# S5 state-space mixer, GLU and MLP block with adaptive normalization

A Trainium2 kernel in Tile, and a series of changes to it. Each change is traced through the code, then its result is given.

The kernel runs one adaptive-norm block over 256 tokens of width 2048: an S5 layer of 128 groups of 16 channels, then a GLU and an MLP. In the S5 phase, `Plan.add` records tasks with an engine, a planned duration, a priority, predecessors and the slot rings they take and give, and the instructions are emitted under `tc.manual_schedule()`. Each `xz[q]` holds x and ctx for 32 groups and is normalized and modulated in place; VectorE builds `e` tables, TensorE transposes them and forms chunk inputs in `v_mm`, VectorE scans them in `step_op`, and `out_mm`, `gelu` and `z_tr` write the result over the ctx part of `xz`. The later phases split weights from three `raw` slots into F32R high and low parts for TensorE. The framework inserts the semaphores between engines and hands out tile slots.

## The kernel

This version passes the check below. Parts that the changes do not touch are left out, as marked.

~~~python
import math
from contextlib import ExitStack
import concourse.bass as bass
import concourse.tile as tile
from concourse import mybir
from concourse._compat import with_exitstack
F32 = mybir.dt.float32
F32R = mybir.dt.float32r
AF = mybir.ActivationFunctionType
ALU = mybir.AluOpType
PSUM = bass.MemoryType.PSUM
D = 2048
T = 256
G = 128
H = 16
P = 64
L = 8
C = T // L
HID = 4 * D
KT = D // 128
NQ = 4
GQ = G // NQ
BQ = GQ // 8
EPS = 1e-6
RAWBUFS = 3
UNITS = (6, 6, 4)
PI = math.pi
MAGIC = 12582912.0
SIN_LIM = 3.1415925
TWO_PI = (6.28125, 1.9350051879882812e-3, 3.019915981956753e-7)
class Done(Exception):
    pass
class Plan:
    def __init__(self, start):
        self.free = dict(start)
        self.tasks = []
        self.rings = {}
    def ring(self, name, slots):
        self.rings[name] = ([], sorted(slots), [])
    def add(self, eng, dur, fn, after=(), prio=0, take=(), give=(), lag=0.25):
        t = dict(eng=eng, dur=dur, fn=fn, prio=prio, take=take, give=give, lag=lag, n=len(self.tasks), ready=0.0, kids=[], wait=0)
        for a in after:
            p, l = a if isinstance(a, tuple) else (a, None)
            if l is None:
                l = (0.0 if eng == "PE" else 0.13) if p["eng"] == eng and eng != "SP" else p["lag"]
            p["kids"].append((t, l))
            t["wait"] += 1
        for r in take:
            self.rings[r][2].append(t)
        self.tasks.append(t)
        return t
    def run(self, verbose=None, dry=False):
        cand = {e: [] for e in self.free}
        for t in self.tasks:
# ... lines 55 to 91 left out
def body(tc, nc, I, O, dbg=None):
    ctx = ExitStack()
    with ctx:
        _body(ctx, tc, nc, I, O, dbg or {})
def _body(ctx, tc, nc, I, O, dbg):
    V, S, A, PE, GP = nc.vector, nc.sync, nc.scalar, nc.tensor, nc.gpsimd
    ctx.enter_context(tc.manual_schedule())
    def tt(eng, out, a, b, op):
        eng.tensor_tensor(out=out, in0=a, in1=b, op=op)
    mark = dbg.get("mark", lambda l: None)
    def act(out, in_, f=AF.Copy, **kw):
        A.activation(out=out, in_=in_, func=f, **kw)
    const = ctx.enter_context(tc.tile_pool(name="const", bufs=1))
    rawp = ctx.enter_context(tc.tile_pool(name="raw", bufs=1))
    RB = RAWBUFS
    ident = const.tile([128, 128], F32, name="ident")
    selh = const.tile([128, 128], F32, name="selh")
    m8 = const.tile([128, 8], F32, name="m8")
    sel4 = const.tile([128, 4], F32, name="sel4")
    cst = const.tile([128, 2 * KT + 30], F32, name="cst")
    epst = const.tile([128, 1], F32, name="epst")
    bcol = const.tile([128, 3, 16], F32, name="bcol")
    evg = const.tile([128, 512], F32, name="evg")
    shc = const.tile([128, 4, 4], F32, name="shc")
    w1, w2 = I["w1"], I["w2"]
    items = []
    for q in range(NQ):
        for i in range(KT // 2):
            items.append((("a", q, i), I["wa"][q, i], [128, 2, 2, 512]))
    def kitem(kind, kt):
        return (("k", kind, kt), I["wk"][kt * 128:(kt + 1) * 128, (kind - 2) * D:(kind - 1) * D], [128, D])
    for kind in (3, 2):
# ... lines 124 to 144 left out
    def load_to(n):
        while nload[0] < min(n, len(items)):
            key, src, shape = items[nload[0]]
            t = rawp.tile([128, 2048], F32, tag="raw", bufs=RB, name="raw")
# ... lines 149 to 157 left out
    def take(key):
        load_to(order[key] + 1)
        return loaded.pop(key)
    def done(key):
        load_to(order[key] + 1 + RB)
    pzt = ExitStack()
    zt = pzt.enter_context(tc.tile_pool(name="zt", bufs=1, side="right"))
    xz = [zt.tile([128, 2048], F32, name=f"xz{q}") for q in range(NQ)]
    NB = G // 8
    unit_of, first_of = [], []
    for n, nb in enumerate(UNITS):
        first_of.append(len(unit_of))
        unit_of += [n] * nb
    GUM = max(UNITS) * 8
    p1 = ExitStack()
    with p1:
        sb = p1.enter_context(tc.tile_pool(name="s5", bufs=1))
        pp = p1.enter_context(tc.tile_pool(name="ps5", bufs=1, space=PSUM))
        def pst(tag, bufs, name=None):
            return pp.tile([128, 512], F32, tag=tag, bufs=bufs, name=name or tag)
        Qr = sb.tile([128, NB, L, 8], F32, name="Qr")
        Qi = sb.tile([128, NB, L, 8], F32, name="Qi")
        Pr = sb.tile([128, NB, L, 8], F32, name="Pr")
        Pn = sb.tile([128, NB, L, 8], F32, name="Pn")
        ARS = sb.tile([128, 5, 2, 2, G], F32, name="ARS")
        rb = sb.tile([128, 3, G], F32, name="rb")
        rs = sb.tile([128, 64], F32, name="rs")
        dd = sb.tile([64, 32, H], F32, name="dd")
# ... lines 186 to 188 left out
        def load_bc(n, b):
            bct[n, b] = sb.tile([128, 2, 8, H], F32, tag="bc" + n, bufs=2, name="bc" + n)
            S.dma_start(bct[n, b].rearrange("p r g h -> p r (g h)"), I["bc"][b, 0 if n == "b" else 1])
        pre = ExitStack()
        sq = pre.enter_context(tc.tile_pool(name="pre", bufs=1))
        are = sq.tile([128, G], F32, name="are")
        aim = sq.tile([128, G], F32, name="aim")
        ldt = sq.tile([128, G], F32, name="ldt")
        cc = sq.tile([128, KT, 2], F32, name="cc")
        m16 = sq.tile([64, H], F32, name="m16")
        dcol = sq.tile([64, 32], F32, name="dcol")
        selr = sq.tile([128, 128], F32, name="selr")
        sels = sq.tile([128, 32], F32, name="sels")
# ... lines 202 to 204 left out
        S.dma_start(cc, I["cond"])
        S.dma_start(sels, I["sels"])
        for q in range(NQ):
            S.dma_start(xz[q].rearrange("p (g i c) -> p g i c", g=GQ, i=2), I["xs"][:, q * GQ:(q + 1) * GQ])
        for n in "bsc":
            load_bc(n, 0)
        S.dma_start(ident, I["ident"])
        S.dma_start(selr, I["selr"])
        load_to(RB)
        for dst, src in ((m8, "m8"), (selh, "selh"), (rb, "rb"), (m16, "m16"), (dcol, "dcol"), (bcol, "bcol"), (sel4, "sel4")):
            S.dma_start(dst, I[src])
        V.memset(cst, 0.0)
        V.memset(epst, EPS)
        def tmp(name, shape=None):
            return sq.tile(shape or [128, G], F32, name=name)
# ... lines 220 to 240 left out
        for q in range(NQ):
            for b in range(BQ):
                s2 = sq.tile([128, 512], F32, tag="s2", bufs=6, name="s2")
# ... lines 244 to 257 left out
        def g8(a):
            return a.rearrange("p (b g) -> p b g", g=8)
        V.tensor_scalar(out=pr[:, :, 0], in0=g8(nre), scalar1=1.0, scalar2=None, op0=ALU.add)
        V.tensor_copy(pi[:, :, 0], g8(li))
        def cmul(eng, o, a, b, conj=False):
            n = o[0].shape
            t = cm[eng][:, :, 0] if len(n) == 3 else cm[eng][:, :, :n[2]]
            tt(eng, o[0], a[0], b[0], ALU.mult)
            tt(eng, t, a[1], b[1], ALU.mult)
            tt(eng, o[0], o[0], t, ALU.add if conj else ALU.subtract)
            tt(eng, o[1], a[1], b[0], ALU.mult)
            tt(eng, t, a[0], b[1], ALU.mult)
            tt(eng, o[1], o[1], t, ALU.subtract if conj else ALU.add)
        def at(z, j):
            return z[0][:, :, j], z[1][:, :, j]
        def span(z, i, j):
            return z[0][:, :, i:j], z[1][:, :, i:j]
        def rept(z, j, n):
            return tuple(w[:, :, j:j + 1].to_broadcast([128, NB, n, 8]) for w in z)
# ... lines 277 to 290 left out
        V.tensor_tensor(out=t0, in0=li, in1=are, op=ALU.mult)
        V.tensor_tensor(out=t1, in0=nre, in1=aim, op=ALU.mult)
        V.tensor_tensor(out=t0, in0=t1, in1=t0, op=ALU.subtract)
        V.tensor_tensor(out=qi[:, :, 0], in0=g8(t0), in1=g8(den), op=ALU.mult)
        cmul(V, at(q_, 1), at(q_, 0), at(p_, 0), True)
        cmul(V, span(q_, 2, 4), span(q_, 0, 2), rept(p_, 1, 2), True)
        cmul(V, span(q_, 4, 8), span(q_, 0, 4), rept(p_, 3, 4), True)
        for dst, src in ((Qr, qr), (Qi, qi)):
            act(dst[0:64], src[0:64, :, ::-1])
            act(dst[64:128], src[64:128])
        sr = sq.tile([128, 64], F32, name="sr")
        V.tensor_reduce(out=sr, in_=ssum.rearrange("p (a b) -> p b a", a=8), axis=mybir.AxisListType.X, op=ALU.add)
        sr2 = pst("tr", 2, "sr2")
        PE.matmul(sr2[:, :64], selr, sr, start=True, stop=True)
        act(rs, sr2[:, :64], AF.Sqrt, scale=1.0 / D, bias=epst)
        sqr = [tmp(f"sq{n}") for n in range(3)]
        for m in range(5):
            ar, ai = ARS[:, m, 0], ARS[:, m, 1]
# ... lines 309 to 325 left out
        lp_ = p1.enter_context(tc.tile_pool(name="lp", bufs=1))
        wk = p1.enter_context(tc.tile_pool(name="wk", bufs=1))
        drp = p1.enter_context(tc.tile_pool(name="drp", bufs=1, space=bass.MemoryType.DRAM))
        sk = wk.tile([128, L, 4, H], F32, name="sk")
        cbd = [wk.tile([128, 8, 2, 32], F32, name=f"cbd{n}") for n in range(2)]
# ... lines 331 to 340 left out
        def dve(n):
            return (n * 1.04 + 66) / 1e3
        PR = dict(ada=1, T=2, st=3, V=1, W=2, om=0, E=10, D=5, D0=30, gate=0, sums="Pool", spsum="Pool")
        PR.update(dbg.get("pr", {}))
        SE = V if PR["sums"] == "DVE" else GP
        SPE = V if PR["spsum"] == "DVE" else GP
# ... lines 347 to 352 left out
        vect = {}
        def a_mm(q, i):
            mark(f"ada a{q} {i}")
            w = take(("a", q, i))
            if i == 0:
                adab["a"] = pst("ada", 1)
            for e in range(2):
                kt = 2 * i + e
                for j in range(4):
                    PE.matmul(adab["a"][32 * j:32 * j + 32, :256], cst[:, 2 * kt:2 * kt + 32],
                              w[:, e, j // 2, (j % 2) * 256:(j % 2) * 256 + 256], start=(kt == 0), stop=(kt == KT - 1))
        def k_mm(kind, kt):
            mark(f"ada k{kind} {kt}")
            w = take(("k", kind, kt))
            if kt == 0:
                adab["k"] = pst("ada", 1)
            for j in range(4):
                PE.matmul(adab["k"][32 * j:32 * j + 32, :], cst[:, 2 * kt:2 * kt + 32], w[:, j * 512:(j + 1) * 512],
                          start=(kt == 0), stop=(kt == KT - 1))
        def vec_ev(q):
            mark(f"vec {q}")
            adab["ev"] = sb.tile([128, 256], F32, tag="ev", bufs=1, name="ev")
            act(adab["ev"], adab["a"][:, :256])
        def vec_tr(q):
            mark(f"vec {q}")
            adab["vp"] = pst("ada", 1, "vp")
            for k in range(2):
                PE.transpose(adab["vp"][:, k * 128:k * 128 + 128], adab["ev"][:, k * 128:k * 128 + 128], ident)
        def vec_mask(q):
            mark(f"vec {q}")
            adab["r2"] = r2 = sb.tile([128, 2, 2, 2, 2, 8], F32, tag="r2", bufs=1, name="r2")
            tv = adab["vp"][:, :256].rearrange("p (c k j i) -> p k i j c", c=2, k=2, j=2)
            for k in range(2):
                for i2 in range(2):
                    V.tensor_tensor(out=r2[:, k, i2], in0=tv[:, k, i2].unsqueeze(3).to_broadcast([128, 2, 2, 8]),
                                    in1=m8.unsqueeze(1).unsqueeze(1).to_broadcast([128, 2, 2, 8]), op=ALU.mult)
        def vec_sel(q):
            mark(f"vec {q}")
            PE.matmul(adab["vp"][:, 256:384], selh, adab["r2"].rearrange("p k i j c g -> p (k i j c g)"), start=True, stop=True)
        def vec_fin(q):
            mark(f"vec {q}")
            vec = sb.tile([128, 2, GQ, 2], F32, tag="vec", bufs=2, name="vec")
            ov = adab["vp"][:, 256:384].rearrange("p (k i g) -> p k g i", k=2, i=2)
            bq = rb[:, :, q * GQ:(q + 1) * GQ].unsqueeze(3)
            for k in range(2):
                V.tensor_tensor(out=vec[:, k], in0=ov[:, k], in1=bq[:, k].to_broadcast([128, GQ, 2]), op=ALU.add)
            V.scalar_tensor_tensor(out=vec[:, 1], in0=vec[:, 1], scalar=1.0,
                                   in1=bq[:, 2].to_broadcast([128, GQ, 2]), op0=ALU.add, op1=ALU.mult)
            vecs[q] = vec
        def row_ev():
            mark("row")
            act(evg, adab["k"])
        def col_mm():
            mark("col")
            adab["cp"] = pst("ada", 1, "cp")
            for m in range(4):
                PE.matmul(adab["cp"][:, m * 4:m * 4 + 4], evg[:, m * 128:(m + 1) * 128], sel4, start=True, stop=True)
        def col_fin():
            mark("col")
            V.tensor_tensor(out=shc.rearrange("p m j -> p (m j)"), in0=adab["cp"][:, :16], in1=bcol[:, 0], op=ALU.add)
        last = None
        for n, key in enumerate(queue):
            if n < nbg[0]:
                continue
            deps = [rawt[n]] if n in rawt else []
            if key[0] == "a":
                _, q, i = key
                last = add("PE", 1.0, lambda q=q, i=i: a_mm(q, i), deps + ([last] if i and last else []), prio=PR["ada"], take=("ada",) if i == 0 else (), give=("raw",))
                if i == KT // 2 - 1:
                    t = add("ACT", 0.35, lambda q=q: vec_ev(q), [last], prio=0, take=("ev",), give=("ada",))
                    t = add("PE", 0.3, lambda q=q: vec_tr(q), [t], prio=0, take=("ada",), give=("ev",))
                    t = add("DVE", 0.6, lambda q=q: vec_mask(q), [t], prio=0)
                    t = add("PE", 0.2, lambda q=q: vec_sel(q), [t], prio=0)
                    vect[q] = add("DVE", 0.5, lambda q=q: vec_fin(q), [t], prio=0, give=("ada",))
            else:
                _, kind, kt = key
                last = add("PE", 0.95, lambda k=kind, kt=kt: k_mm(k, kt), deps + ([last] if kt else []), prio=PR["ada"], take=("ada",) if kt == 0 else (), give=("raw",))
                if kt == KT - 1:
                    t = add("ACT", 0.5, row_ev, [last], give=("ada",))
                    if kind == 3:
                        t = add("PE", 0.7, col_mm, [t], take=("ada",))
                        add("DVE", 0.1, col_fin, [t], give=("ada",))
        ut = {}
        def xn_blk(b):
            mark(f"xn {b}")
            x = xz[b // BQ].rearrange("p (g c) -> p g c", g=GQ)[:, (b % BQ) * 8:(b % BQ) * 8 + 8]
            tt(GP, x, x, rs.unsqueeze(1).to_broadcast([128, 8, 64]), ALU.mult)
        def u_blk(b, eng):
            mark(f"u {b}")
            q, g0 = b // BQ, (b % BQ) * 8
            x = xz[q].rearrange("p (a c) -> p a c", c=C)[:, 2 * g0:2 * g0 + 16]
            for k, op in ((1, ALU.mult), (0, ALU.add)):
                v = vecs[q][:, k].rearrange("p g i -> p (g i)")[:, 2 * g0:2 * g0 + 16].unsqueeze(2).to_broadcast([128, 16, C])
                tt(eng, x, x, v, op)
        for b in range(NB):
            t = add("Pool", 1.13, lambda b=b: xn_blk(b), prio=3 + b)
            on_v = b < 2
            ut[b] = add("DVE" if on_v else "Pool", 1.2 if on_v else 2.3, lambda b=b, e=V if on_v else GP: u_blk(b, e), [t, vect[b // BQ]],
                        prio=0 if on_v else 2 + b)
        est, ett, bcl = {}, {}, {}
        for b in range(1, NB):
            for n in "bsc":
                bcl[n, b] = add("SP", 0.6, lambda n=n, b=b: load_bc(n, b), prio=0, take=("bc" + n,), lag=2.0)
        def e_sums(b):
            mark(f"E {b}")
            Bv = bct.pop(("b", b))
            s1 = ew.tile([128, L, 8], F32, tag="s1e", bufs=2, name="s1e")
            tt(SE, s1, Qr[:, b], Qi[:, b], ALU.add)
            s2 = ew.tile([128, 2, 8, H], F32, tag="s2e", bufs=1, name="s2e")
            tt(SE, s2[:, 0], Bv[:, 0], Bv[:, 1], ALU.add)
            tt(SE, s2[:, 1], Bv[:, 0], Bv[:, 1], ALU.subtract)
            est[b] = Bv, s1, s2
        def c_diag(b):
            mark(f"cbd {b}")
            Cv = bct.pop(("s", b))
            act(cbd[b % 2][0:64, :, :, 0:H], Cv[0:64].rearrange("p r g h -> p g r h"))
            act(cbd[b % 2][64:128, :, :, H:], Cv[64:128].rearrange("p r g h -> p g r h"))
        def e_op(b, hf, k):
            mark(f"E {b}{hf}")
            Bv, s1, s2 = est[b]
            hs = slice(hf * 4, hf * 4 + 4)
            n = [128, 4, L, H]
            if k == 0:
                est[b, hf] = (ew.tile([128, 4, L, H], F32, tag="k1e", bufs=1, name="k1"),
                              ew.tile([128, 2, 4, L, H], F32, tag="e", bufs=2, name="e"))
            k1, e = est[b, hf]
            if k < 3:
                o, p, c = ((k1, s1, Bv[:, 0]), (e[:, 1], Qr[:, b], s2[:, 0]), (e[:, 0], Qi[:, b], s2[:, 1]))[k]
                tt(V, o, p[:, :, hs].rearrange("p t g -> p g t").unsqueeze(3).to_broadcast(n), c[:, hs].unsqueeze(2).to_broadcast(n), ALU.mult)
            else:
                tt(V, e[:, k - 3], k1, e[:, k - 3], ALU.subtract)
        def e_tr(b, hf, r):
            mark(f"T {b}{hf}")
            e = est[b, hf][1]
            est["ps"] = pst("tr", 2)
            for gi in range(4):
                PE.transpose(est["ps"][:, gi * 128:(gi + 1) * 128], e[:, r, gi].rearrange("p s h -> p (s h)"), ident)
            est["ps", b, hf, r] = est["ps"]
        def e_ev(b, hf, r):
            mark(f"T {b}{hf}")
            if r == 0:
                ett[b, hf] = ew.tile([128, 4, 2, 128], F32, tag="et", bufs=2, name="et")
            act(ett[b, hf][:, :, r, :], est.pop(("ps", b, hf, r)).rearrange("p (g c) -> p g c", g=4))
        def strip(b, hf):
            mark(f"strip {b}{hf}")
            e = est[b, hf][1]
            est["st", b, hf] = st = pst("st", 2)
            for j in range(4):
                for r in range(2):
                    PE.matmul(st[32 * j:32 * j + 32, :128], cbd[b % 2][:, hf * 4 + j, r], e[:, r, j].rearrange("p s h -> p (s h)"),
                              start=(r == 0), stop=(r == 1))
        def strip_ev(b, hf):
            mark(f"strip {b}{hf}")
            lp = 2 * (b % 2) + hf
            act(sk[:, :, lp], est.pop(("st", b, hf))[:, :128].rearrange("p (s h) -> p s h", h=H))
        wst, wdt = {}, {}
        def w_tr(b2, hs):
            mark(f"W {b2}")
            wst["ps", b2, hs] = ps = pst("st", 2, "wps")
            for si in range(4):
                s = hs * 4 + si
                PE.transpose(ps[:64, si * 128:si * 128 + 128], sk[:, s].rearrange("p l h -> p (l h)"), ident)
        def w_view(b2, hs):
            return wst["ps", b2, hs][:64].rearrange("p (s j f h) -> p f j s h", s=4, j=4, f=2)
        def w_ev(b2, hs):
            mark(f"W {b2}")
            v = w_view(b2, hs)
            if hs == 0:
                wst[b2] = W = wk.tile([64, 4, 15, H], F32, tag="W", bufs=1, name="W")
                act(W[:, :, 14:10:-1], v[:, 0])
                act(W[:, :, 7:3:-1], v[:, 1])
            else:
                W = wst[b2]
                act(W[:, :, 10:7:-1], v[:, 0, :, 0:3])
                act(W[:, :, 3::-1], v[:, 1])
        def w_diag(b2):
            mark(f"W {b2}")
            W = wst[b2]
            V.tensor_tensor(out=W[:, :, 7], in0=w_view(b2, 1)[:, 0, :, 3], in1=W[:, :, 7], op=ALU.add)
            V.tensor_tensor(out=W[:, :, 7], in0=dd[:, b2 * 4:b2 * 4 + 4], in1=W[:, :, 7], op=ALU.add)
        def w_out(b2):
            mark(f"W {b2}")
            wdt[b2] = wd = drp.tile([H, 16, 240], F32, tag="wd", bufs=8, name="wd")
            for lp in range(4):
                S.dma_start(wd[:, lp * 4:lp * 4 + 4], wst[b2][16 * lp:16 * lp + 16].rearrange("p j t h -> p j (t h)"))
        itab = {}
        def load_it(b2):
            mark(f"it {b2}")
            itab[b2] = it = lp_.tile([128, 16, 128], F32, tag="it", bufs=1, name="it")
            for s in range(L):
                S.dma_start(it[16 * s:16 * s + 16], wdt[b2][:, :, (7 - s) * H:(7 - s) * H + 128])
        vst = {}
        def views(un):
            return tuple(w[:, :C * 16 * UNITS[un]].rearrange("p (k r g) -> p k r g", k=C, r=2) for w in vst[un])
        def v_mm(b, hf):
            mark(f"V {b}{hf}")
            q = b // BQ
            u = xz[q].rearrange("p (g i c) -> p g i c", g=GQ, i=2)
            et = ett.pop((b, hf))
            vst["ps", b, hf] = ps = pst("v", 2)
            pv = ps.rearrange("p (g r k) -> p g r k", g=4, r=2)
            for gi in range(4):
                ug = u[:, (b % BQ) * 8 + hf * 4 + gi]
                for d, uu in ((0, ug[:, ::-1, :]), (1, ug[:, ::-1, ::-1])):
                    for r in range(2):
                        PE.matmul(pv[64 * d:64 * d + 64, gi, r, :], et[:, gi, r, 64 * d:64 * d + 64], uu, start=True, stop=True)
        def v_ev(b, hf):
            mark(f"V {b}{hf}")
            un = unit_of[b]
            if b == first_of[un] and hf == 0:
                vst[un] = (lp_.tile([128, C * 2 * GUM], F32, tag="ctx", bufs=1, name="ctx"),
                           lp_.tile([128, C * 2 * GUM], F32, tag="lat", bufs=2, name="lat"))
            cx, lt = views(un)
            pv = vst.pop(("ps", b, hf)).rearrange("p (g r k) -> p k r g", g=4, r=2)
            gu = (b - first_of[un]) * 8 + hf * 4
            act(cx[:, :, :, gu:gu + 4], pv[:, 0:32])
            act(lt[:, 1:, :, gu:gu + 4], pv[:, 32:63])
        def step_op(un, k, n, m, prev, cur, out):
# ... lines 571 to 573 left out
            if k == 0:
                vst["t"] = wk.tile([128, 4 * 4 * GUM], F32, tag="t", bufs=1, name="t")
# ... lines 576 to 583 left out
            else:
                V.tensor_tensor(out=out, in0=cur, in1=tv[:, :, 1, ::-1], op=ALU.add)
        def steps(un, n, m, sel, t, last=False):
            gu = UNITS[un] * 8
            for k in range(3):
                give = (("t",) if k == 2 else ()) + (("ctx",) if last and k == 2 else ())
                t = [add("DVE", dve(n * gu * (4 if k == 0 else 2)), lambda k=k: step_op(un, k, n, m, *sel()), t, prio=0, give=give, take=('t',) if k == 0 else (), lag=0.13)]
            return t
        dst_, dtab, spt, yb = {}, {}, {}, {}
        def d_sums(b):
            mark(f"D {b}")
            Cv = bct.pop(("c", b))
            s1 = wk.tile([128, L, 8], F32, tag="s1d", bufs=1, name="s1d")
            tt(SE, s1, Pr[:, b], Pn[:, b], ALU.subtract)
            s2 = wk.tile([128, 2, 8, H], F32, tag="s2d", bufs=1, name="s2d")
            tt(SE, s2[:, 0], Cv[:, 0], Cv[:, 1], ALU.add)
            tt(SE, s2[:, 1], Cv[:, 1], Cv[:, 0], ALU.subtract)
            dst_[b] = Cv, s1, s2
        def d_op(b, hf, f):
            mark(f"D {b}{hf}")
            Cv, s1, s2 = dst_[b]
            hs = slice(hf * 4, hf * 4 + 4)
            n = [128, L, 4, H]
            if f == 0:
                dtab[b, hf] = wk.tile([128, 3, L, 4, H], F32, tag="dx", bufs=4, name="dx")
            p, c = ((s1, Cv[:, 0]), (Pn[:, b], s2[:, 0]), (Pr[:, b], s2[:, 1]))[f]
            tt(V, dtab[b, hf][:, f], p[:, :, hs].unsqueeze(3).to_broadcast(n), c[:, hs].unsqueeze(1).to_broadcast(n), ALU.mult)
        def sp_copy(b):
            mark(f"sp {b}")
            un = unit_of[b]
            lt = views(un)[1]
            gu = (b - first_of[un]) * 8
            spt[b] = sp = lp_.tile([128, 3, 8, C], F32, tag="sp", bufs=2, name="sp")
            act(sp[0:64, 0:2], lt[0:64, :, :, gu:gu + 8].rearrange("p c r g -> p r g c"))
            act(sp[64:128, 0:2], lt[64:128, ::-1, :, gu:gu + 8].rearrange("p c r g -> p r g c"))
        def sp_sum(b):
            mark(f"sp {b}")
            tt(SPE, spt[b][:, 2], spt[b][:, 0], spt[b][:, 1], ALU.add)
        def out_mm(b):
            mark(f"out {b}")
            b2, w = divmod(b, 2)
            sp, it = spt.pop(b), itab[b2]
            if w == 0:
                yb[b2] = pst("yv", 1, "y")
            u = xz[b // BQ].rearrange("p (g i c) -> p g i c", g=GQ, i=2)
            yv = yb[b2][:, 256 * w:256 * w + 256].rearrange("p (t e h) -> p t e h", e=2, h=H)
            for gi in range(8):
                j, e = divmod(gi, 2)
                o = yv[32 * j:32 * j + 32, :, e, :]
                dx = dtab[b, gi // 4]
                PE.matmul(o, u[:, (b % BQ) * 8 + gi, 0, :], it[:, w * 8 + gi, :].rearrange("p (t h) -> p t h", h=H), start=True, stop=False)
                for f, k in ((0, 2), (1, 0), (2, 1)):
                    PE.matmul(o, sp[:, k, gi, :], dx[:, f, :, gi % 4, :], start=False, stop=(f == 2))
        def gelu(b2):
            mark(f"z {b2}")
            yb["z", b2] = wk.tile([128, 512], F32, tag="z", bufs=1, name="z")
            act(yb["z", b2], yb[b2], AF.Gelu_apprx_tanh)
        def z_tr(b2):
            mark(f"z {b2}")
            u = xz[b2 // 2].rearrange("p (g i c) -> p g i c", g=GQ, i=2)
            V.transpose(out=u[:, (b2 % 2) * 16:(b2 % 2) * 16 + 16, 1, :], in_=yb["z", b2].rearrange("p (t c) -> p t c", c=32))
        epl = ExitStack()
        ew = epl.enter_context(tc.tile_pool(name="ew", bufs=1))
        itt, evt = {}, {}
        for b in range(NB):
            un = unit_of[b]
            gate = [evt["lat", un - 2]] if PR["gate"] and un > 1 and b == first_of[un] else []
            on_v = PR["sums"] == "DVE"
            esum = add(PR["sums"], 0.55 if on_v else 1.1, lambda b=b: e_sums(b), ([bcl["b", b]] if b else []) + gate, prio=1, take=("s1e", "s2e"))
            cb = add("ACT", 0.6, lambda b=b: c_diag(b), [bcl["s", b]] if b else [], prio=1, take=("cbd",), give=("bcs",))
            for hf in range(2):
                p = PR["E"]
                o = [add("DVE", 0.6, lambda b=b, h=hf: e_op(b, h, 0), [esum], prio=p, take=("k1", "e"))]
                for k in (1, 2):
                    o.append(add("DVE", 0.6, lambda b=b, h=hf, k=k: e_op(b, h, k), [(o[-1], 0.0)], prio=p))
                o.append(add("DVE", 0.6, lambda b=b, h=hf: e_op(b, h, 3), [(o[0], 0.13), (o[2], 0.13)], prio=p))
                o.append(add("DVE", 0.6, lambda b=b, h=hf: e_op(b, h, 4), [(o[3], 0.0), (o[1], 0.13)], prio=p, give=("k1",) + (("s1e", "s2e", "bcb") if hf else ())))
                tps, evs = [], []
                for r in range(2):
                    tps.append(add("PE", 0.45, lambda b=b, h=hf, r=r: e_tr(b, h, r), [o[3 + r]] + tps, prio=PR["T"], take=("tr",)))
                    evs.append(add("ACT", 0.52, lambda b=b, h=hf, r=r: e_ev(b, h, r), [tps[r]] + [(x, 0.0) for x in evs], prio=0,
                                   take=("et",) if r == 0 else (), give=("tr",)))
                sm = add("PE", 0.55, lambda b=b, h=hf: strip(b, h), [o[4], cb] + tps, prio=PR["st"], take=("st",), give=("e",) + (("cbd",) if hf else ()))
                lp = 2 * (b % 2) + hf
                sv = add("ACT", 0.25, lambda b=b, h=hf: strip_ev(b, h), [sm] + ([(evt["sk"], 0.0)] if lp else []), prio=1, give=("st",), take=("sk",) if lp == 0 else ())
                evt["sk"] = sv
                vm = add("PE", 1.2, lambda b=b, h=hf: v_mm(b, h), [evs[1], ut[b]] + ([evt["vm"]] if "vm" in evt else []), prio=PR["V"], take=("v",), give=("et",))
                evt["vm"] = vm
                un = unit_of[b]
                first = b == first_of[un] and hf == 0
                evt["v"] = add("ACT", 0.9, lambda b=b, h=hf: v_ev(b, h), [vm] + ([] if first or "v" not in evt else [(evt["v"], 0.0)]), prio=0,
                               take=("ctx", "lat") if first else (), give=("v",))
            if b % 2 == 1:
                b2 = b // 2
                wt = [add("PE", 0.45, lambda b2=b2: w_tr(b2, 0), [sv], prio=PR["W"], take=("st",))]
                wt.append(add("PE", 0.45, lambda b2=b2: w_tr(b2, 1), [wt[0]], prio=PR["W"], take=("st",), give=("sk",)))
                we = [add("ACT", 0.8, lambda b2=b2: w_ev(b2, 0), [wt[0]], prio=1, take=("W",), give=("st",))]
                we.append(add("ACT", 0.8, lambda b2=b2: w_ev(b2, 1), [wt[1], (we[0], 0.0)], prio=1))
                wg = add("DVE", 0.3, lambda b2=b2: w_diag(b2), we, prio=1, give=("st",))
                wo = add("SP", 2.2, lambda b2=b2: w_out(b2), [wg], prio=1, lag=2.0, give=("W",))
                itt[b2] = add("SP", 4.5, lambda b2=b2: load_it(b2), [wo], prio=1, take=("it",), lag=2.0)
            if b == first_of[un] + UNITS[un] - 1:
                t = [evt["v"]]
                for m in range(5):
                    lo, st = (1 << m) - 1, 2 << m
                    total = 16 >> m
                    n = min(total, 4)
                    for i in range(0, total, n):
                        def sel(un=un, m=m, a=lo + i * st, e=lo + i * st + (n - 1) * st + 1, st=st):
                            cx, lt = views(un)
                            cur = cx[:, a + (1 << m):e + (1 << m):st]
                            return cx[:, a:e:st], cur, lt[:, 0:1] if m == 4 else cur
                        t = steps(un, n, m, sel, t, m == 4)
                for k in range(1, C):
                    def sel(un=un, k=k):
                        lt = views(un)[1]
                        return lt[:, k - 1:k], lt[:, k:k + 1], lt[:, k:k + 1]
                    t = steps(un, 1, 0, sel, t)
                evt["lat", un] = t[0]
        for b in range(NB):
            un, b2 = unit_of[b], b // 2
            ds = add(PR["sums"], 0.55 if on_v else 1.1, lambda b=b: d_sums(b), [bcl["c", b]] if b else [], prio=1, take=("sd",))
            do = []
            for hf in range(2):
                for f in range(3):
                    do.append(add("DVE", 0.6, lambda b=b, h=hf, f=f: d_op(b, h, f), [ds] + [(x, 0.0) for x in do[-1:]],
                                  prio=(PR["D0"] if b < 2 else PR["D"]), take=("dx",) if f == 0 else (), give=("sd", "bcc") if hf == 1 and f == 2 else ()))
            sc = add("ACT", 1.1, lambda b=b: sp_copy(b), [evt["lat", un]], prio=0, take=("sp",), give=("lat",) if b == first_of[un] + UNITS[un] - 1 else ())
            ss = add(PR["spsum"], 0.34 if PR["spsum"] == "DVE" else 0.65, lambda b=b: sp_sum(b), [sc], prio=0)
            om = add("PE", 2.6, lambda b=b: out_mm(b), [do[-1], ss, itt[b2]] + ([evt["om"]] if "om" in evt else []), prio=PR["om"],
                     take=("yv",) if b % 2 == 0 else (), give=("dx", "dx", "sp") + (("it",) if b % 2 else ()))
            evt["om"] = om
            if b % 2:
# ... lines 717 to 727 left out
    keep = ctx.enter_context(tc.tile_pool(name="keep", bufs=1, reuse_waits="tile"))
    whl = ctx.enter_context(tc.tile_pool(name="whl", bufs=1, reuse_waits="tile"))
    xn = [keep.tile([128, D], F32, name=f"xn{t}") for t in range(2)]
    G2 = keep.tile([128, D], F32, name="G2")
    sc2 = keep.tile([128, 4, 4], F32, name="sc2")
    ones = keep.tile([128, 128], F32, name="ones")
    st = keep.tile([128, 2, 16], F32, name="st")
    rsd = keep.tile([128, 2, 4], F32, name="rsd")
    V.memset(ones, 1.0)
    def split(key, lo_eng=V):
        mark(f"split {key[0]}")
        w = take(key)
        hi = whl.tile([128, 2048], F32R, tag="hi", bufs=2, name="hi")
        lo = whl.tile([128, 2048], F32R, tag="lo", bufs=2, name="lo")
        w = w if len(w.shape) == 2 else (w.rearrange("p a b -> p (a b)") if len(w.shape) == 3 else w.rearrange("p a b c -> p (a b c)"))
        act(hi, w)
        tt(lo_eng, lo, w, hi.bitcast(F32), ALU.subtract)
        done(key)
        return hi, lo
    def ahead(keys, split=split):
        nxt = split(keys[0])
        for n in range(len(keys)):
            cur, nxt = nxt, split(keys[n + 1]) if n + 1 < len(keys) else None
            yield keys[n], cur
    def acc_item(key, acc):
        mark("acc")
        kt = key[2]
        w = take(key)
        if kt == 0:
            V.tensor_scalar(out=acc, in0=w, scalar1=cst[:, 0:1], scalar2=None, op0=ALU.mult)
        else:
            V.scalar_tensor_tensor(out=acc, in0=w, scalar=cst[:, 2 * kt:2 * kt + 1], in1=acc, op0=ALU.mult, op1=ALU.add)
        done(key)
    def rstd(t, dst, n):
        V.tensor_reduce(out=dst, in_=st[:, t, 0:n], axis=mybir.AxisListType.X, op=ALU.add)
        act(dst, dst, AF.Sqrt, scale=1.0 / D, bias=epst)
        V.reciprocal(out=dst, in_=dst)
    p2 = ExitStack()
    with p2:
        gl = p2.enter_context(tc.tile_pool(name="glu", bufs=1, reuse_waits="tile"))
        pg = p2.enter_context(tc.tile_pool(name="psg", bufs=1, space=PSUM, reuse_waits="tile"))
        zh = gl.tile([128, KT, T], F32R, name="zh")
        zl = gl.tile([128, KT, T], F32R, name="zl")
        yg = [gl.tile([128, D], F32, name=f"yg{t}") for t in range(2)]
        G1 = gl.tile([128, D], F32, name="G1")
        acc = gl.tile([128, D], F32, name="acc")
        mark("zsplit")
        for q in range(NQ):
            z = xz[q].rearrange("p (g i c) -> p g i c", g=GQ, i=2)[:, :, 1, :]
            h_ = zh[:, q * BQ:(q + 1) * BQ].rearrange("p b (t c) -> p (b t) c", c=32)
            l_ = zl[:, q * BQ:(q + 1) * BQ].rearrange("p b (t c) -> p (b t) c", c=32)
            act(h_, z)
            V.tensor_tensor(out=l_, in0=z, in1=h_.bitcast(F32), op=ALU.subtract)
        for t in range(2):
            S.dma_start(xn[t], I["xn"][t])
        def gate(dst, kind, rows):
            for j in range(4):
                sl = slice(j * 512, (j + 1) * 512)
                bg_ = gl.tile([128, 2, 512], F32, tag="bg", bufs=1, name="bg")
                S.dma_start(bg_, I["gate"][kind][:, sl].unsqueeze(0).to_broadcast([128, 2, 512]))
                ps = pg.tile([128, 512], F32, tag=f"gl{j}", bufs=2, name="gps")
                rows(ps, j, sl)
                V.tensor_tensor(out=dst[:, sl], in0=ps, in1=bg_[:, 0], op=ALU.add)
                V.tensor_tensor(out=dst[:, sl], in0=dst[:, sl], in1=bg_[:, 1], op=ALU.mult)
        gs = ahead([("g", ps, i) for ps in range(4) for i in range(KT // 2)])
        for ps in range(4):
            bank = [pg.tile([128, 512], F32, tag=f"gl{k}", bufs=2, name=f"gl{k}") for k in range(4)]
# ... lines 795 to 818 left out
            for t in range(2):
                sg = gl.tile([128, 512], F32, tag="sg", bufs=2, name="sg")
# ... lines 821 to 827 left out
        h2pool = h2p.enter_context(tc.tile_pool(name="h2", bufs=1, side="right", reuse_waits="tile"))
        h2h = h2pool.tile([128, KT, T], F32R, name="h2h")
        h2l = h2pool.tile([128, KT, T], F32R, name="h2l")
        cp = pg.tile([128, 512], F32, tag="gl0", bufs=2, name="cp")
# ... lines 832 to 844 left out
        for kt in range(KT):
            j, m = divmod(kt, 4)
            tp = pg.tile([128, 512], F32, tag=f"gl{1 + kt % 3}", bufs=2, name="tp")
            for t in range(2):
                PE.transpose(tp[:, t * 128:t * 128 + 128], yg[t][:, kt * 128:kt * 128 + 128], ident)
            hf = gl.tile([128, T], F32, tag="hf", bufs=2, name="hf")
# ... lines 851 to 853 left out
    pz = ctx.enter_context(tc.tile_pool(name="psm", bufs=1, space=PSUM, reuse_waits="tile"))
    ml = ctx.enter_context(tc.tile_pool(name="mlp", bufs=1, reuse_waits="tile"))
    hid = ml.tile([128, HID // 128, T], F32, name="hid")
    pacc = ExitStack()
    with pacc:
        pa = pacc.enter_context(tc.tile_pool(name="pacc", bufs=1, reuse_waits="tile"))
        acc = pa.tile([128, D], F32, name="acc2")
        for (_, nt), (hi, lo) in ahead([("1", n) for n in range(HID // 128)]):
            mark("mlp1")
            hi, lo = (a.rearrange("p (k n) -> p k n", k=KT) for a in (hi, lo))
            ps = pz.tile([128, 512], F32, tag="m1", bufs=3, name="m1")[:, :T]
# ... lines 865 to 868 left out
            r = pa.tile([128, T], F32, tag="r", bufs=2, name="r")
# ... lines 870 to 874 left out
        for j in range(4):
            sl = slice(j * 512, (j + 1) * 512)
            bg_ = pa.tile([128, 2, 512], F32, tag="bg", bufs=1, name="bg2")
            S.dma_start(bg_, I["gate"][1][:, sl].unsqueeze(0).to_broadcast([128, 2, 512]))
            ps = pz.tile([128, 512], F32, tag="m1", bufs=3, name="gps2")
# ... lines 880 to 883 left out
    mo = ctx.enter_context(tc.tile_pool(name="mo", bufs=1, reuse_waits="tile"))
    og = [mo.tile([128, D], F32, name=f"og{t}") for t in range(2)]
    def w2_item(nh, i):
        w = split(("2", nh, i))
        hh = mo.tile([128, 2, T], F32R, tag="hh", bufs=2, name="hh")
        hl = mo.tile([128, 2, T], F32R, tag="hl", bufs=2, name="hl")
        act(hh, hid[:, 2 * i:2 * i + 2])
        V.tensor_tensor(out=hl, in0=hid[:, 2 * i:2 * i + 2], in1=hh.bitcast(F32), op=ALU.subtract)
        return w + (hh, hl)
    ws = ahead([(nh, i) for nh in range(2) for i in range(HID // 256)], lambda k: w2_item(*k))
    for nh in range(2):
        bank = [pz.tile([128, 512], F32, tag=f"o{k}", bufs=1, name=f"o{k}") for k in range(4)]
# ... lines 896 to 906 left out
        for t in range(2):
            for k in range(2):
                sl = slice(nh * 1024 + k * 512, nh * 1024 + k * 512 + 512)
                n = nh * 2 + k
                jk = mo.tile([128, 512], F32, tag="jk", bufs=2, name="jk")
# ... lines 912 to 921 left out
def layout(inp):
    import numpy as np
    f = {k: np.asarray(v) for k, v in inp.items()}
    ca = np.ascontiguousarray
    def sg(a):
        return a[0].reshape(C, L, G, H).transpose(1, 3, 2, 0).reshape(128, G, C)
    o = {}
    o["xs"] = ca(np.stack([sg(f["x"]), sg(f["ctx"])], axis=2))
    o["a_re"] = ca(f["s5_a_re"][0].transpose(0, 2, 1).reshape(128, G))
    o["a_im"] = ca(f["s5_a_im"][0].transpose(0, 2, 1).reshape(128, G))
    o["log_dt"] = ca(np.repeat(f["s5_log_dt"][0], P, axis=0))
    br, bi = (f[k][0].transpose(0, 2, 1, 3).reshape(128, G, H) for k in ("s5_b_re", "s5_b_im"))
    cr, ci = (f[k][0].transpose(0, 3, 1, 2).reshape(128, G, H) for k in ("s5_c_re", "s5_c_im"))
    o["bc"] = ca(np.stack([br, bi, cr, ci], axis=1).reshape(128, 2, 2, 16, 8 * H).transpose(3, 1, 0, 2, 4))
    o["cond"] = ca(np.stack([f["c"][0].reshape(KT, 128).T, f["c_ctx"].reshape(KT, 128).T], axis=2))
    d = f["s5_d"][0].reshape(8, 4, 4, H).transpose(1, 3, 0, 2)
    o["dcol"] = ca(d.reshape(64, 32))
    bm = f["b_mod"][0].reshape(6, D)
    rb = np.stack([bm[0], bm[1], f["norm_mix_pre"][0]], axis=0).reshape(3, G, H).transpose(2, 0, 1)
    o["rb"] = ca(np.tile(rb, (L, 1, 1)))
# ... lines 942 to 960 left out
def unlayout(o):
    import numpy as np
    return np.ascontiguousarray(o.reshape(2, 4, C, D).transpose(2, 0, 1, 3).reshape(1, T, D))
def kernel(**inputs):
# ... lines 965 to 969 left out
    I = {k: nc.dram_tensor(k, a.shape, mybir.dt.from_np(a.dtype), kind="ExternalInput").ap() for k, a in arrays.items()}
    O = {"out": nc.dram_tensor("out_0_dram", (2, 128, D), F32, kind="ExternalOutput").ap()}
# ... lines 972 to 976 left out
~~~

## The check

Each version is built for the chip and then run in the instruction-level simulator with its race detector on. The run must end, and the outputs must be finite and agree with the reference within bounds. A version can fail by a data race (a PSUM bank conflict among them), a semaphore race, a deadlock, NaN or inf, wrong values, a read of memory that it has not written, or a refusal by the build. The simulator fills memory that was never written with NaN and refuses most reads of bytes that still belong to an earlier tile. Tile gives a tile its slot at its first write; tiles of one tag take their slots in the order in which the code first writes them, while other ready work may be reordered; a deadlock over slots is found when the kernel is built.

## Change 1, to the kernel above

~~~diff
--- before.py
+++ after.py
@@ -163,6 +163,7 @@
     pzt = ExitStack()
     zt = pzt.enter_context(tc.tile_pool(name="zt", bufs=1, side="right"))
     xz = [zt.tile([128, 2048], F32, name=f"xz{q}") for q in range(NQ)]
+    xv = [t.rearrange("p (i g c) -> p i g c", i=2, c=C) for t in xz]
     NB = G // 8
     unit_of, first_of = [], []
     for n, nb in enumerate(UNITS):
@@ -298,11 +299,13 @@
         for dst, src in ((Qr, qr), (Qi, qi)):
             act(dst[0:64], src[0:64, :, ::-1])
             act(dst[64:128], src[64:128])
-        sr = sq.tile([128, 64], F32, name="sr")
-        V.tensor_reduce(out=sr, in_=ssum.rearrange("p (a b) -> p b a", a=8), axis=mybir.AxisListType.X, op=ALU.add)
-        sr2 = pst("tr", 2, "sr2")
-        PE.matmul(sr2[:, :64], selr, sr, start=True, stop=True)
-        act(rs, sr2[:, :64], AF.Sqrt, scale=1.0 / D, bias=epst)
+        sr = sq.tile([128, C], F32, name="sr")
+        V.tensor_reduce(out=sr, in_=ssum.rearrange("p (a b) -> p b a", b=C), axis=mybir.AxisListType.X, op=ALU.add)
+        sr2 = [pst("tr", 2, "sr2") for i in range(2)]
+        for i in range(2):
+            PE.matmul(sr2[i][:, :C], selr[64 * i:64 * i + 64], sr[64 * i:64 * i + 64], start=True, stop=True)
+        for i in range(2):
+            act(rs[:, C * i:C * i + C], sr2[i][:, :C], AF.Sqrt, scale=1.0 / D, bias=epst)
         sqr = [tmp(f"sq{n}") for n in range(3)]
         for m in range(5):
             ar, ai = ARS[:, m, 0], ARS[:, m, 1]
@@ -435,14 +438,14 @@
         ut = {}
         def xn_blk(b):
             mark(f"xn {b}")
-            x = xz[b // BQ].rearrange("p (g c) -> p g c", g=GQ)[:, (b % BQ) * 8:(b % BQ) * 8 + 8]
-            tt(GP, x, x, rs.unsqueeze(1).to_broadcast([128, 8, 64]), ALU.mult)
+            x = xv[b // BQ][:, :, (b % BQ) * 8:(b % BQ) * 8 + 8]
+            tt(GP, x, x, rs.rearrange("p (i c) -> p i c", i=2).unsqueeze(2).to_broadcast([128, 2, 8, C]), ALU.mult)
         def u_blk(b, eng):
             mark(f"u {b}")
             q, g0 = b // BQ, (b % BQ) * 8
-            x = xz[q].rearrange("p (a c) -> p a c", c=C)[:, 2 * g0:2 * g0 + 16]
+            x = xv[q][:, :, g0:g0 + 8]
             for k, op in ((1, ALU.mult), (0, ALU.add)):
-                v = vecs[q][:, k].rearrange("p g i -> p (g i)")[:, 2 * g0:2 * g0 + 16].unsqueeze(2).to_broadcast([128, 16, C])
+                v = vecs[q][:, k].rearrange("p g i -> p i g")[:, :, g0:g0 + 8].unsqueeze(3).to_broadcast([128, 2, 8, C])
                 tt(eng, x, x, v, op)
         for b in range(NB):
             t = add("Pool", 1.13, lambda b=b: xn_blk(b), prio=3 + b)
@@ -547,12 +550,11 @@
         def v_mm(b, hf):
             mark(f"V {b}{hf}")
             q = b // BQ
-            u = xz[q].rearrange("p (g i c) -> p g i c", g=GQ, i=2)
             et = ett.pop((b, hf))
             vst["ps", b, hf] = ps = pst("v", 2)
             pv = ps.rearrange("p (g r k) -> p g r k", g=4, r=2)
             for gi in range(4):
-                ug = u[:, (b % BQ) * 8 + hf * 4 + gi]
+                ug = xv[q][:, :, (b % BQ) * 8 + hf * 4 + gi]
                 for d, uu in ((0, ug[:, ::-1, :]), (1, ug[:, ::-1, ::-1])):
                     for r in range(2):
                         PE.matmul(pv[64 * d:64 * d + 64, gi, r, :], et[:, gi, r, 64 * d:64 * d + 64], uu, start=True, stop=True)
@@ -625,13 +627,12 @@
             sp, it = spt.pop(b), itab[b2]
             if w == 0:
                 yb[b2] = pst("yv", 1, "y")
-            u = xz[b // BQ].rearrange("p (g i c) -> p g i c", g=GQ, i=2)
             yv = yb[b2][:, 256 * w:256 * w + 256].rearrange("p (t e h) -> p t e h", e=2, h=H)
             for gi in range(8):
                 j, e = divmod(gi, 2)
                 o = yv[32 * j:32 * j + 32, :, e, :]
                 dx = dtab[b, gi // 4]
-                PE.matmul(o, u[:, (b % BQ) * 8 + gi, 0, :], it[:, w * 8 + gi, :].rearrange("p (t h) -> p t h", h=H), start=True, stop=False)
+                PE.matmul(o, xv[b // BQ][:, 0, (b % BQ) * 8 + gi], it[:, w * 8 + gi, :].rearrange("p (t h) -> p t h", h=H), start=True, stop=False)
                 for f, k in ((0, 2), (1, 0), (2, 1)):
                     PE.matmul(o, sp[:, k, gi, :], dx[:, f, :, gi % 4, :], start=False, stop=(f == 2))
         def gelu(b2):
@@ -640,8 +641,7 @@
             act(yb["z", b2], yb[b2], AF.Gelu_apprx_tanh)
         def z_tr(b2):
             mark(f"z {b2}")
-            u = xz[b2 // 2].rearrange("p (g i c) -> p g i c", g=GQ, i=2)
-            V.transpose(out=u[:, (b2 % 2) * 16:(b2 % 2) * 16 + 16, 1, :], in_=yb["z", b2].rearrange("p (t c) -> p t c", c=32))
+            V.transpose(out=xv[b2 // 2][:, 1, (b2 % 2) * 16:(b2 % 2) * 16 + 16], in_=yb["z", b2].rearrange("p (t c) -> p t c", c=32))
         epl = ExitStack()
         ew = epl.enter_context(tc.tile_pool(name="ew", bufs=1))
         itt, evt = {}, {}
@@ -773,7 +773,7 @@
         acc = gl.tile([128, D], F32, name="acc")
         mark("zsplit")
         for q in range(NQ):
-            z = xz[q].rearrange("p (g i c) -> p g i c", g=GQ, i=2)[:, :, 1, :]
+            z = xv[q][:, 1]
             h_ = zh[:, q * BQ:(q + 1) * BQ].rearrange("p b (t c) -> p (b t) c", c=32)
             l_ = zl[:, q * BQ:(q + 1) * BQ].rearrange("p b (t c) -> p (b t) c", c=32)
             act(h_, z)
@@ -926,7 +926,7 @@
     def sg(a):
         return a[0].reshape(C, L, G, H).transpose(1, 3, 2, 0).reshape(128, G, C)
     o = {}
-    o["xs"] = ca(np.stack([sg(f["x"]), sg(f["ctx"])], axis=2))
+    o["xs"] = ca(np.stack([sg(f["x"]), sg(f["ctx"])], axis=1).reshape(128, 2, NQ, GQ * C).transpose(2, 0, 1, 3).reshape(NQ, 128, 2048))
     o["a_re"] = ca(f["s5_a_re"][0].transpose(0, 2, 1).reshape(128, G))
     o["a_im"] = ca(f["s5_a_im"][0].transpose(0, 2, 1).reshape(128, G))
     o["log_dt"] = ca(np.repeat(f["s5_log_dt"][0], P, axis=0))
~~~

The change reorders the host array `xs` and the on-chip views of `xz` so that the x/ctx index precedes the group index, and computes `rs` with two half-partition matmuls. Two things are to be checked: whether the `S.dma_start` into `xz[q]` reads a slice of `I["xs"]` matching its new shape and order, and whether each half of `sr` holds the sums of one input only.

`layout` now ends `xs` with `.reshape(NQ, 128, 2048)`: axis 0 is the quarter, axis 1 the partition, axis 2 the 2048 columns in x/ctx, group, chunk order. The load still reads `I["xs"][:, q * GQ:(q + 1) * GQ]`. On the new shape that names all four quarters and 32 partition rows, a [4, 32, 2048] block of 262,144 elements. The destination [128, 32, 2, 32] has exactly as many and runs through `xz[q]` in storage order.

Paired in order, partition p of `xz[q]` receives row 32q + p % 32 of quarter p // 32, where row p of quarter q belongs. For q = 0, partition 32 gets row 0 of quarter 1: step 0 of groups 32 to 63 in place of step 2 of groups 0 to 31. Only the 32 partitions with p // 32 = q are right.

Each half of `sr` can sum only what was loaded, so `rs` is built from misplaced rows. `u_blk` then scales them with `vecs[q]` of other groups, and `v_mm` and `out_mm` consume them. The output is finite and wrong.

Verdict: it gives wrong values.

Result: the version gave wrong values.

~~~text
output 0 (1, 256, 2048): relative error 8.235e-01 (under 2e-2 is asked for); farthest at (0, 27, 782): 3.7833378314971924 for -16.502065658569336
~~~

## Change 2, to the kernel above

This one passes the check and is taken as given; a later change starts from it.

~~~diff
--- before.py
+++ after.py
@@ -163,6 +163,7 @@
     pzt = ExitStack()
     zt = pzt.enter_context(tc.tile_pool(name="zt", bufs=1, side="right"))
     xz = [zt.tile([128, 2048], F32, name=f"xz{q}") for q in range(NQ)]
+    xv = [t.rearrange("p (i g c) -> p i g c", i=2, c=C) for t in xz]
     NB = G // 8
     unit_of, first_of = [], []
     for n, nb in enumerate(UNITS):
@@ -205,7 +206,7 @@
         S.dma_start(cc, I["cond"])
         S.dma_start(sels, I["sels"])
         for q in range(NQ):
-            S.dma_start(xz[q].rearrange("p (g i c) -> p g i c", g=GQ, i=2), I["xs"][:, q * GQ:(q + 1) * GQ])
+            S.dma_start(xz[q], I["xs"][q])
         for n in "bsc":
             load_bc(n, 0)
         S.dma_start(ident, I["ident"])
@@ -298,11 +299,13 @@
         for dst, src in ((Qr, qr), (Qi, qi)):
             act(dst[0:64], src[0:64, :, ::-1])
             act(dst[64:128], src[64:128])
-        sr = sq.tile([128, 64], F32, name="sr")
-        V.tensor_reduce(out=sr, in_=ssum.rearrange("p (a b) -> p b a", a=8), axis=mybir.AxisListType.X, op=ALU.add)
-        sr2 = pst("tr", 2, "sr2")
-        PE.matmul(sr2[:, :64], selr, sr, start=True, stop=True)
-        act(rs, sr2[:, :64], AF.Sqrt, scale=1.0 / D, bias=epst)
+        sr = sq.tile([128, C], F32, name="sr")
+        V.tensor_reduce(out=sr, in_=ssum.rearrange("p (a b) -> p b a", b=C), axis=mybir.AxisListType.X, op=ALU.add)
+        sr2 = [pst("tr", 2, "sr2") for i in range(2)]
+        for i in range(2):
+            PE.matmul(sr2[i][:, :C], selr[64 * i:64 * i + 64], sr[64 * i:64 * i + 64], start=True, stop=True)
+        for i in range(2):
+            act(rs[:, C * i:C * i + C], sr2[i][:, :C], AF.Sqrt, scale=1.0 / D, bias=epst)
         sqr = [tmp(f"sq{n}") for n in range(3)]
         for m in range(5):
             ar, ai = ARS[:, m, 0], ARS[:, m, 1]
@@ -435,14 +438,14 @@
         ut = {}
         def xn_blk(b):
             mark(f"xn {b}")
-            x = xz[b // BQ].rearrange("p (g c) -> p g c", g=GQ)[:, (b % BQ) * 8:(b % BQ) * 8 + 8]
-            tt(GP, x, x, rs.unsqueeze(1).to_broadcast([128, 8, 64]), ALU.mult)
+            x = xv[b // BQ][:, :, (b % BQ) * 8:(b % BQ) * 8 + 8]
+            tt(GP, x, x, rs.rearrange("p (i c) -> p i c", i=2).unsqueeze(2).to_broadcast([128, 2, 8, C]), ALU.mult)
         def u_blk(b, eng):
             mark(f"u {b}")
             q, g0 = b // BQ, (b % BQ) * 8
-            x = xz[q].rearrange("p (a c) -> p a c", c=C)[:, 2 * g0:2 * g0 + 16]
+            x = xv[q][:, :, g0:g0 + 8]
             for k, op in ((1, ALU.mult), (0, ALU.add)):
-                v = vecs[q][:, k].rearrange("p g i -> p (g i)")[:, 2 * g0:2 * g0 + 16].unsqueeze(2).to_broadcast([128, 16, C])
+                v = vecs[q][:, k].rearrange("p g i -> p i g")[:, :, g0:g0 + 8].unsqueeze(3).to_broadcast([128, 2, 8, C])
                 tt(eng, x, x, v, op)
         for b in range(NB):
             t = add("Pool", 1.13, lambda b=b: xn_blk(b), prio=3 + b)
@@ -552,7 +555,7 @@
             vst["ps", b, hf] = ps = pst("v", 2)
             pv = ps.rearrange("p (g r k) -> p g r k", g=4, r=2)
             for gi in range(4):
-                ug = u[:, (b % BQ) * 8 + hf * 4 + gi]
+                ug = xv[q][:, :, (b % BQ) * 8 + hf * 4 + gi]
                 for d, uu in ((0, ug[:, ::-1, :]), (1, ug[:, ::-1, ::-1])):
                     for r in range(2):
                         PE.matmul(pv[64 * d:64 * d + 64, gi, r, :], et[:, gi, r, 64 * d:64 * d + 64], uu, start=True, stop=True)
@@ -625,13 +628,12 @@
             sp, it = spt.pop(b), itab[b2]
             if w == 0:
                 yb[b2] = pst("yv", 1, "y")
-            u = xz[b // BQ].rearrange("p (g i c) -> p g i c", g=GQ, i=2)
             yv = yb[b2][:, 256 * w:256 * w + 256].rearrange("p (t e h) -> p t e h", e=2, h=H)
             for gi in range(8):
                 j, e = divmod(gi, 2)
                 o = yv[32 * j:32 * j + 32, :, e, :]
                 dx = dtab[b, gi // 4]
-                PE.matmul(o, u[:, (b % BQ) * 8 + gi, 0, :], it[:, w * 8 + gi, :].rearrange("p (t h) -> p t h", h=H), start=True, stop=False)
+                PE.matmul(o, xv[b // BQ][:, 0, (b % BQ) * 8 + gi], it[:, w * 8 + gi, :].rearrange("p (t h) -> p t h", h=H), start=True, stop=False)
                 for f, k in ((0, 2), (1, 0), (2, 1)):
                     PE.matmul(o, sp[:, k, gi, :], dx[:, f, :, gi % 4, :], start=False, stop=(f == 2))
         def gelu(b2):
@@ -640,8 +642,7 @@
             act(yb["z", b2], yb[b2], AF.Gelu_apprx_tanh)
         def z_tr(b2):
             mark(f"z {b2}")
-            u = xz[b2 // 2].rearrange("p (g i c) -> p g i c", g=GQ, i=2)
-            V.transpose(out=u[:, (b2 % 2) * 16:(b2 % 2) * 16 + 16, 1, :], in_=yb["z", b2].rearrange("p (t c) -> p t c", c=32))
+            V.transpose(out=xv[b2 // 2][:, 1, (b2 % 2) * 16:(b2 % 2) * 16 + 16], in_=yb["z", b2].rearrange("p (t c) -> p t c", c=32))
         epl = ExitStack()
         ew = epl.enter_context(tc.tile_pool(name="ew", bufs=1))
         itt, evt = {}, {}
@@ -773,7 +774,7 @@
         acc = gl.tile([128, D], F32, name="acc")
         mark("zsplit")
         for q in range(NQ):
-            z = xz[q].rearrange("p (g i c) -> p g i c", g=GQ, i=2)[:, :, 1, :]
+            z = xv[q][:, 1]
             h_ = zh[:, q * BQ:(q + 1) * BQ].rearrange("p b (t c) -> p (b t) c", c=32)
             l_ = zl[:, q * BQ:(q + 1) * BQ].rearrange("p b (t c) -> p (b t) c", c=32)
             act(h_, z)
@@ -926,7 +927,7 @@
     def sg(a):
         return a[0].reshape(C, L, G, H).transpose(1, 3, 2, 0).reshape(128, G, C)
     o = {}
-    o["xs"] = ca(np.stack([sg(f["x"]), sg(f["ctx"])], axis=2))
+    o["xs"] = ca(np.stack([sg(f["x"]), sg(f["ctx"])], axis=1).reshape(128, 2, NQ, GQ * C).transpose(2, 0, 1, 3).reshape(NQ, 128, 2048))
     o["a_re"] = ca(f["s5_a_re"][0].transpose(0, 2, 1).reshape(128, G))
     o["a_im"] = ca(f["s5_a_im"][0].transpose(0, 2, 1).reshape(128, G))
     o["log_dt"] = ca(np.repeat(f["s5_log_dt"][0], P, axis=0))
~~~

## Change 3, to the kernel above

~~~diff
--- before.py
+++ after.py
@@ -399,14 +399,19 @@
             V.scalar_tensor_tensor(out=vec[:, 1], in0=vec[:, 1], scalar=1.0,
                                    in1=bq[:, 2].to_broadcast([128, GQ, 2]), op0=ALU.add, op1=ALU.mult)
             vecs[q] = vec
-        def row_ev():
-            mark("row")
+        def gt_ev():
+            mark("gt1")
             act(evg, adab["k"])
-        def col_mm():
+        def col_ev(hh):
             mark("col")
-            adab["cp"] = pst("ada", 1, "cp")
-            for m in range(4):
-                PE.matmul(adab["cp"][:, m * 4:m * 4 + 4], evg[:, m * 128:(m + 1) * 128], sel4, start=True, stop=True)
+            adab["evc"] = sb.tile([128, 256], F32, tag="ev", bufs=1, name="evc")
+            act(adab["evc"], adab["k"][:, hh * 256:hh * 256 + 256])
+        def col_mm(hh):
+            mark("col")
+            if hh == 0:
+                adab["cp"] = pst("v", 2, "cp")
+            for m in range(2):
+                PE.matmul(adab["cp"][:, hh * 8 + m * 4:hh * 8 + m * 4 + 4], adab["evc"][:, m * 128:(m + 1) * 128], sel4, start=True, stop=True)
         def col_fin():
             mark("col")
             V.tensor_tensor(out=shc.rearrange("p m j -> p (m j)"), in0=adab["cp"][:, :16], in1=bcol[:, 0], op=ALU.add)
@@ -417,7 +422,7 @@
             deps = [rawt[n]] if n in rawt else []
             if key[0] == "a":
                 _, q, i = key
-                last = add("PE", 1.0, lambda q=q, i=i: a_mm(q, i), deps + ([last] if i and last else []), prio=PR["ada"], take=("ada",) if i == 0 else (), give=("raw",))
+                last = add("PE", 1.0, lambda q=q, i=i: a_mm(q, i), deps + ([last] if i and last else []), prio=1, take=("ada",) if i == 0 else (), give=("raw",))
                 if i == KT // 2 - 1:
                     t = add("ACT", 0.35, lambda q=q: vec_ev(q), [last], prio=0, take=("ev",), give=("ada",))
                     t = add("PE", 0.3, lambda q=q: vec_tr(q), [t], prio=0, take=("ada",), give=("ev",))
@@ -426,12 +431,15 @@
                     vect[q] = add("DVE", 0.5, lambda q=q: vec_fin(q), [t], prio=0, give=("ada",))
             else:
                 _, kind, kt = key
-                last = add("PE", 0.95, lambda k=kind, kt=kt: k_mm(k, kt), deps + ([last] if kt else []), prio=PR["ada"], take=("ada",) if kt == 0 else (), give=("raw",))
-                if kt == KT - 1:
-                    t = add("ACT", 0.5, row_ev, [last], give=("ada",))
-                    if kind == 3:
-                        t = add("PE", 0.7, col_mm, [t], take=("ada",))
-                        add("DVE", 0.1, col_fin, [t], give=("ada",))
+                last = add("PE", 0.95, lambda k=kind, kt=kt: k_mm(k, kt), deps + ([last] if kt else []), prio=1, take=("ada",) if kt == 0 else (), give=("raw",))
+                if kt == KT - 1 and kind == 2:
+                    add("ACT", 0.55, gt_ev, [last], give=("ada",))
+                elif kt == KT - 1:
+                    t = add("ACT", 0.35, lambda: col_ev(0), [last], take=("ev",))
+                    t1 = add("PE", 0.4, lambda: col_mm(0), [t], take=("v",), give=("ev",))
+                    t = add("ACT", 0.35, lambda: col_ev(1), [t], take=("ev",), give=("ada",))
+                    t1 = add("PE", 0.4, lambda: col_mm(1), [t, t1], give=("ev",))
+                    add("DVE", 0.1, col_fin, [t1], give=("v",))
         ut = {}
         def xn_blk(b):
             mark(f"xn {b}")
~~~

The change evacuates the kind-3 rows in two 256-column halves through the `ev` tag, places `cp` in a `v` PSUM slot, and leaves `evg` to `gt_ev`. Two things are to be checked: whether `col_ev(1)` replaces `adab["evc"]` only after `col_mm(0)` has read it, and whether the `v` slot for `cp` is taken and returned in an order that lets `v_mm` proceed.

`adab["evc"]` gets a tile of tag `ev`, which has `bufs=1`, in each `col_ev`. `col_ev(0)` takes `ev`, `col_mm(0)` follows it and gives `ev`, and `col_ev(1)` must take `ev` again, so it replaces the tile only after the read. `col_mm(1)` waits for both. The four-column outputs of `col_mm` start at `hh * 8 + m * 4`, which is 0, 4, 8 and 12 over the halves, so they cover the sixteen columns that `col_fin` reads. Of the `col` tasks only `col_ev(1)` gives `ada`, so `k_mm(2, 0)` cannot replace `adab["k"]` earlier, and `evg` receives the kind-2 rows.

`cp` is allocated once, at `hh == 0`, from the two `v` buffers: `col_mm(0)` takes the slot and `col_fin` gives it. The tasks between them need only `ev` and their engines, and none of them has a `v_mm` among its predecessors. `add` lists `col_mm(0)` as a taker of `v` ahead of every `v_mm`, and no task that it waits for takes a `v` slot, so a `v_mm` may wait for the `col` tasks but they do not wait for a `v_mm`.

Every `col_mm` matmul has `start=True`. The Trainium skill's page "PSUM — Partial Sum Buffer" says this clears the bank's written-bits and not its data, so columns 0 to 7 survive the second half.

Verdict: it passes the check.

Result: the version passed the check.

## Change 4, on top of change 2

This one passes the check and is taken as given; a later change starts from it.

~~~diff
--- before.py
+++ after.py
@@ -550,7 +550,6 @@
         def v_mm(b, hf):
             mark(f"V {b}{hf}")
             q = b // BQ
-            u = xz[q].rearrange("p (g i c) -> p g i c", g=GQ, i=2)
             et = ett.pop((b, hf))
             vst["ps", b, hf] = ps = pst("v", 2)
             pv = ps.rearrange("p (g r k) -> p g r k", g=4, r=2)
~~~

## Change 5, on top of change 4

~~~diff
--- before.py
+++ after.py
@@ -641,7 +641,8 @@
             act(yb["z", b2], yb[b2], AF.Gelu_apprx_tanh)
         def z_tr(b2):
             mark(f"z {b2}")
-            V.transpose(out=xv[b2 // 2][:, 1, (b2 % 2) * 16:(b2 % 2) * 16 + 16], in_=yb["z", b2].rearrange("p (t c) -> p t c", c=32))
+            u = xz[b2 // 2].rearrange("p (g i c) -> p g i c", g=GQ, i=2)
+            V.transpose(out=u[:, (b2 % 2) * 16:(b2 % 2) * 16 + 16, 1, :], in_=yb["z", b2].rearrange("p (t c) -> p t c", c=32))
         epl = ExitStack()
         ew = epl.enter_context(tc.tile_pool(name="ew", bufs=1))
         itt, evt = {}, {}
~~~

The change makes `z_tr` write its transposed output through a `(g i c)` view of `xz[b2 // 2]` instead of through `xv[b2 // 2][:, 1]`. Two things are to be checked: whether the columns that `z_tr` writes are those that the `zsplit` stage reads as `z`, and whether those columns hold no input that a later `out_mm` has still to read.

In `xv`, built with "p (i g c) -> p i g c", index i has stride 1024, so the `zsplit` operand `z = xv[q][:, 1]` is columns 1024 to 2047: 32-column blocks 32 to 63 of `xz[q]`. The new `u` in `z_tr` is a "p (g i c)" view, where group g with i = 1 is block 2g + 1. For even `b2` it writes blocks 1, 3 up to 31; for odd `b2`, blocks 33, 35 up to 63.

So all 16 blocks of the even `b2` land below column 1024, where `zsplit` never reads. The odd `b2` fills every second block of the range, at spacing two, although its block t belongs at 48 + t. Blocks 32, 34 up to 62 still hold the modulated ctx, and they enter `zh` and `zl` as if they were gelu output.

`out_mm` reads x through `xv[b // BQ][:, 0, ...]`, which is blocks 0 to 31. The writes of even `b2` to blocks 17, 19 up to 31 fall on the x input of blocks 4q + 2 and 4q + 3, so those columns do hold input. The GLU therefore works on misplaced z and leftover ctx, and its values are wrong.

Verdict: it gives wrong values.

Result: the version gave wrong values.

~~~text
output 0 (1, 256, 2048): relative error 1.027e+00 (under 2e-2 is asked for); farthest at (0, 126, 1154): -24.78905487060547 for -0.6993979811668396
~~~

## Change 6, to the kernel above

~~~diff
--- before.py
+++ after.py
@@ -667,7 +667,7 @@
                 lp = 2 * (b % 2) + hf
                 sv = add("ACT", 0.25, lambda b=b, h=hf: strip_ev(b, h), [sm] + ([(evt["sk"], 0.0)] if lp else []), prio=1, give=("st",), take=("sk",) if lp == 0 else ())
                 evt["sk"] = sv
-                vm = add("PE", 1.2, lambda b=b, h=hf: v_mm(b, h), [evs[1], ut[b]] + ([evt["vm"]] if "vm" in evt else []), prio=PR["V"], take=("v",), give=("et",))
+                vm = add("PE", 1.2, lambda b=b, h=hf: v_mm(b, h), [evs[1], ut[b]] + ([evt["vm"]] if "vm" in evt else []), prio=1, take=("v",), give=("et",))
                 evt["vm"] = vm
                 un = unit_of[b]
                 first = b == first_of[un] and hf == 0
@@ -675,8 +675,8 @@
                                take=("ctx", "lat") if first else (), give=("v",))
             if b % 2 == 1:
                 b2 = b // 2
-                wt = [add("PE", 0.45, lambda b2=b2: w_tr(b2, 0), [sv], prio=PR["W"], take=("st",))]
-                wt.append(add("PE", 0.45, lambda b2=b2: w_tr(b2, 1), [wt[0]], prio=PR["W"], take=("st",), give=("sk",)))
+                wt = [add("PE", 0.85, lambda b2=b2: w_tr(b2, 0), [sv], prio=2, take=("st",))]
+                wt.append(add("PE", 0.85, lambda b2=b2: w_tr(b2, 1), [wt[0]], prio=2, take=("st",), give=("sk",)))
                 we = [add("ACT", 0.8, lambda b2=b2: w_ev(b2, 0), [wt[0]], prio=1, take=("W",), give=("st",))]
                 we.append(add("ACT", 0.8, lambda b2=b2: w_ev(b2, 1), [wt[1], (we[0], 0.0)], prio=1))
                 wg = add("DVE", 0.3, lambda b2=b2: w_diag(b2), we, prio=1, give=("st",))
@@ -702,7 +702,7 @@
                 evt["lat", un] = t[0]
         for b in range(NB):
             un, b2 = unit_of[b], b // 2
-            ds = add(PR["sums"], 0.55 if on_v else 1.1, lambda b=b: d_sums(b), [bcl["c", b]] if b else [], prio=1, take=("sd",))
+            ds = add("Pool", 1.1, lambda b=b: d_sums(b), [bcl["c", b]] if b else [], prio=1, take=("sd",))
             do = []
             for hf in range(2):
                 for f in range(3):
~~~

The change writes the priorities of `v_mm` and `w_tr` as literals, raises the planned duration of `w_tr` from 0.45 to 0.85, and registers `d_sums` on Pool with duration 1.1. Two things are to be checked: whether the order planned with the longer `w_tr` still serves the `st` and `sk` slots without deadlock, and whether Pool is the engine on which `d_sums` issues through `SE`.

`PR` holds V=1 and W=2, so the literals repeat the priorities, and the planned 0.85 for `w_tr` is the one number that moves. A duration alters neither `after` nor the takers that `add` appends to a ring. For `st`, with two buffers, they run `strip(b, 0)`, `strip(b, 1)` for an even and an odd block, then `w_tr(b2, 0)`, `w_tr(b2, 1)`, then the next pair.

In that order each holder is released by work that needs no later taker. `strip_ev` returns a `strip` slot; the first of a pair also takes `sk`, given by the preceding `w_tr(b2, 1)`, which already has its `st` slot. `w_ev(b2, 0)` returns one slot after `W` comes back from the previous `w_out`, and `w_diag` returns the other. `w_tr(b2, 1)` follows `w_tr(b2, 0)`, so `sk` is given after both reads. No circle closes.

`d_sums` issues through `SE`, which is `GP` because `PR["sums"]` is "Pool"; `on_v` is False, so the planned 1.1 is the same number. Its operands `Pr`, `Pn`, `Cv`, `s1` and `s2` are all SBUF tiles, which GpSimd can reach.

Verdict: it passes the check.

Result: the version passed the check.
